# A change to a kernel

A Trainium2 kernel in Tile for eight cores. Each change is traced through the code before it is run; then its result is given, and at the end why.

## The inputs

From the reference program:

~~~python
D_MODEL = 2048
BATCH = 1
SEQ = 256
DEPTH = 2
CHUNK = 64
N_MIXERS = 2
N_LAYERS_A = (DEPTH + 1) // 2
N_LAYERS_B = DEPTH // 2
FOX_HEADS = 16
FOX_HEAD_DIM = D_MODEL // FOX_HEADS
FOX_QKV = FOX_HEADS * FOX_HEAD_DIM
FOX_IN = 3 * FOX_QKV + FOX_HEADS
FOX_Q_BLOCK = 128
FOX_FORGET_BIAS = 3.0
SWA_Q_HEADS = 32
SWA_KV_HEADS = 4
SWA_HEAD_DIM = D_MODEL // SWA_Q_HEADS
SWA_Q = SWA_Q_HEADS * SWA_HEAD_DIM
SWA_KV = SWA_KV_HEADS * SWA_HEAD_DIM
SWA_IN = SWA_Q + 2 * SWA_KV
SWA_WINDOW = 128
SWA_WIN_CHUNKS = SWA_WINDOW // CHUNK
ROPE_THETA = 10000.0
D_FF = 11 * D_MODEL // 4
CONV_WIDTH = 3
EPS = 1e-6
kernel_name = "fox_swa_sink_convglu_hybrid"
_drawn_inputs = setup_float32
def setup_float32(seed: int = 0) -> dict:
    key = jax.random.key(0)
    ks = jax.random.split(key, 17)
    def normal(k, shape, scale):
        return jax.random.normal(k, shape, jnp.float32) * scale
    out_scale = (2 * DEPTH) ** -0.5
    return {
        "x": normal(ks[0], (BATCH, SEQ, D_MODEL), 1.0),
        "attn_norm": 1.0 + normal(ks[1], (DEPTH, D_MODEL), 0.1),
        "ffn_norm": 1.0 + normal(ks[2], (DEPTH, D_MODEL), 0.1),
        "fox_w_in": normal(ks[3], (N_LAYERS_A, D_MODEL, FOX_IN), D_MODEL ** -0.5),
        "fox_f_bias": FOX_FORGET_BIAS + normal(ks[4], (N_LAYERS_A, FOX_HEADS), 0.5),
        "fox_q_norm": 1.0 + normal(ks[5], (N_LAYERS_A, FOX_HEAD_DIM), 0.1),
        "fox_k_norm": 1.0 + normal(ks[6], (N_LAYERS_A, FOX_HEAD_DIM), 0.1),
        "fox_w_out": normal(ks[7], (N_LAYERS_A, FOX_QKV, D_MODEL), FOX_QKV ** -0.5 * out_scale),
        "swa_w_in": normal(ks[8], (N_LAYERS_B, D_MODEL, SWA_IN), D_MODEL ** -0.5),
        "swa_q_norm": 1.0 + normal(ks[9], (N_LAYERS_B, SWA_HEAD_DIM), 0.1),
        "swa_k_norm": 1.0 + normal(ks[10], (N_LAYERS_B, SWA_HEAD_DIM), 0.1),
        "swa_sinks": normal(ks[11], (N_LAYERS_B, SWA_Q_HEADS), 0.5),
        "swa_w_out": normal(ks[12], (N_LAYERS_B, SWA_Q, D_MODEL), SWA_Q ** -0.5 * out_scale),
        "ffn_w_up": normal(ks[13], (DEPTH, D_MODEL, 2 * D_FF), D_MODEL ** -0.5),
        "ffn_conv_w": normal(ks[14], (DEPTH, CONV_WIDTH, D_FF), CONV_WIDTH ** -0.5),
        "ffn_conv_b": normal(ks[15], (DEPTH, D_FF), 0.02),
        "ffn_w_down": normal(ks[16], (DEPTH, D_FF, D_MODEL), D_FF ** -0.5 * out_scale),
    }
def setup_float32(seed=0):
    import zlib
    import numpy as np
    out = dict(_drawn_inputs(seed))
    spreads = {}
    factors = {'fox_q_norm': 3.259,
     'fox_k_norm': 3.726,
     'swa_q_norm': 7.133,
     'swa_k_norm': 7.045,
     'swa_sinks': 8.0,
     'ffn_conv_b': 6.973}
    for name, (base, spread) in spreads.items():
        noise = np.random.default_rng([zlib.crc32(name.encode()), seed]).standard_normal(out[name].shape)
        drawn = base * np.exp(spread * noise) if base else spread * noise
        out[name] = __import__('jax').numpy.asarray(drawn.astype(out[name].dtype))
    for name, factor in factors.items():
        out[name] = (out[name] * factor).astype(out[name].dtype)
    return out
def setup_inputs():
    return {k: jnp.asarray(v).astype(jnp.bfloat16) for k, v in setup_float32(0).items()}
~~~

## The kernel

This version passes the check below. Parts that the changes do not touch are left out, as marked.

~~~python
import numpy as np
import ml_dtypes
from concourse import mybir, bass
BF = mybir.dt.bfloat16
F16 = mybir.dt.float16
F32 = mybir.dt.float32
ACT = mybir.ActivationFunctionType
ALU = mybir.AluOpType
AX = mybir.AxisListType
EPS = 1e-6
D = 2048
NEG = -1e30
# ... lines 13 to 21 left out
def _consts():
    bf = ml_dtypes.bfloat16
    ident = np.eye(128, dtype=np.float32)
# ... lines 25 to 34 left out
    cb = np.concatenate([ident, trineg, negones, causal, swa_a, swa_b], axis=1).astype(bf)
# ... lines 36 to 42 left out
def kernel(tc, ins, outs):
# ... lines 44 to 46 left out
    cb_d = nc.inline_tensor(cb_np, name="cbf")
    cf_d = nc.inline_tensor(cf_np, name="cf32")
    groups = [list(range(8))]
    pid = nc.sync.partition_id()
    pidg = nc.gpsimd.partition_id()
    with (
        tc.sbuf_pool(name="w", bufs=1) as wp,
        tc.sbuf_pool(name="b", bufs=1) as bp,
        tc.sbuf_pool(name="t", bufs=2) as tp,
        tc.psum_pool(name="mm", bufs=5) as mmp,
        tc.psum_pool(name="sm", bufs=3) as smp,
    ):
        def scoped(label):
# ... lines 60 to 69 stand in the diff
            return smp.tile(shape, dt, name=name, tag="sm")
        o_dst = [bp.tile([128, 8, 256], BF, name=f"odst{h}") for h in range(2)]
        x_dst = [bp.tile([128, 8, 256], BF, name=f"xdst{h}") for h in range(2)]
        ag = [[bp.tile([128, 8, 256], BF, name=f"ag{h}{p}") for p in range(3)] for h in range(2)]
        s_dst = [bp.tile([128, 8, 1], F32, name=f"sdst{i}") for i in range(6)]
        shared = [t[:] for t in o_dst + x_dst + ag[0] + ag[1] + s_dst]
        cb = bp.tile([128, 896], BF, name="cb")
        ident16 = bp.tile([128, 128], F16, name="ident16")
        cf = bp.tile([128, 128], F32, name="cf")
        ident = cb[:, 0:128]
        trineg2 = cb[:, 128:384]
        trineg = cb[:, 128:256]
        causal = cb[:, 384:512]
# ... lines 83 to 89 stand in the diff
        sinkb = bp.tile([128, 4], BF, name="sinkb")
        gb = bp.tile([128, 2, 64], BF, name="gb")
        xown = bp.tile([128, 2, 256], BF, name="xown", tag="xtok0")
        ctab = bp.tile([128, 256], F32, name="ctab", tag="xtok1")
        wchain = []
        def wdma(o, i, gate=True):
            d = nc.sync.dma_start(out=o, in_=i)
            if gate and len(wchain) >= 2:
                tc.add_manual_dep(
                    d.ins, wchain[-2].ins.name,
                    mybir.DependencyInfo(mybir.DependencyClass.Sync, mybir.DependencyReason.DATA),
# ... lines 101 to 116 stand in the diff
            g.dma_start(out=xown[:], in_=ins["x"][0, :, bass.ds(pidg * 256, 256)].rearrange("(h p) f -> p h f", p=128))
            g.dma_start(out=cf[:], in_=cf_d[:, 0:128])
            g.dma_start(out=sinkb[:], in_=ins["swa_sinks"][0, bass.ds(pidg * 4, 4)].partition_broadcast(128))
            g.dma_start(out=gb[:, 0, :], in_=ins["swa_q_norm"][0, :].partition_broadcast(128))
            g.dma_start(out=gb[:, 1, :], in_=ins["swa_k_norm"][0, :].partition_broadcast(128))
            g.dma_start(out=ctab[:], in_=cf_d[:, 128:384])
        wfox = wp.tile([128, 16, 770], BF, name="wfox", tag="r1")
        fw = ins["fox_w_in"]
        for c in range(2):
            ks = slice(c * 8, c * 8 + 8)
# ... lines 127 to 133 stand in the diff
        wu = [[None] * 3 for _ in range(2)]
        wd = [None, None]
        def load_up(l):
            t0 = wp.tile([128, 16, 512], BF, name=f"wua{l}")
            t1 = wp.tile([128, 16, 512], BF, name="wub", tag="wub")
            t2 = wp.tile([128, 16, 448], BF, name="wuc", tag="wuc")
            def ld(t, o, col, n):
                for kk in range(2):
                    wdma(t[:, kk * 8:kk * 8 + 8, o:o + n], ins["ffn_w_up"][l, kk * 1024:(kk + 1) * 1024, bass.ds(pid * 704 + col, n)].rearrange("(k p) f -> p k f", p=128))
            ld(t0, 0, 0, 256)
# ... lines 144 to 151 stand in the diff
            for c, (j, ch) in enumerate(((0, 0), (1, 8), (2, 16), (3, 28), (4, 36))):
                wdma(wd[l][:, ch:ch + 8, :], src[j * 128:(j + 1) * 128])
                if j == 2:
                    s4 = src[640:704].rearrange("q (a b) f -> q a b f", b=2)
                    for b in range(2):
                        wdma(wd[l][64 * b:64 * b + 64, 24:28, :], s4[:, :, b, :])
        gconv = bp.tile([128, 6, 258], BF, name="gconv")
        nc.vector.memset(gconv[:, :, 0:2], 0.0)
        nc.vector.tensor_copy(ident16[:], ident)
        ones = bp.tile([128, 1], BF, name="ones")
        nc.vector.memset(ones[:], 1.0)
        mhalf = bp.tile([128, 8], F32, name="mhalf")
        nc.vector.memset(mhalf[:], -0.5)
        kz = [bp.tile([128, 2, 128], F16, name=f"kz{h}") for h in range(2)]
        vz = [bp.tile([128, 2, 128], BF, name=f"vz{h}") for h in range(2)]
        for h in range(2):
# ... lines 168 to 178 stand in the diff
            for t in range(6):
                n = 128 if t < 5 else 64
                nc.tensor.transpose(ps[0:n, t, :], crow[:, t * 128:t * 128 + n], ident[0:8, 0:8])
            nc.vector.tensor_copy(cprm[:, 0:5, :], ps[:, 0:5, :])
            nc.vector.tensor_copy(cprm[0:64, 5, :], ps[0:64, 5, :])
        def cw(l, j, t):
            return cprm[:, t, l * 3 + j:l * 3 + j + 1]
        def cbias(l, t):
            return cprm[:, t, 6 + l:7 + l]
        xT = wp.tile([128, 16, 256], F16, name="xT", tag="r3")
        @scoped('prep_x')
        def prep_x(h):
            hs = slice(h * 128, h * 128 + 128)
            xn = ag[h][1][:].rearrange("p r f -> p (r f)").bitcast(F16)
            ss = tp.tile([128, 1], F32, name="ssx")
            nc.scalar.activation(xn, xraw[h], ACT.Square, scale=float(D) ** -0.5, accum_out=ss[:])
            vx = tp.tile([128, 1], F32, name="vx0")
# ... lines 196 to 215 stand in the diff
            for h in range(2):
                for m in range(2):
                    nc.tensor.transpose(ps[:, m, h * 128:h * 128 + 128], xown[:, h, m * 128:m * 128 + 128], ident)
            nc.vector.tensor_copy(xres[:], ps[:])
        kT = bp.tile([128, 2, 256], F16, name="kT")
# ... lines 221 to 236 stand in the diff
            nk = 128 * (h + 1)
            ssq = tp.tile([128, 4], F32, name="ssq")
            junk = tp.tile([128, 128], BF, name="junkq")
            for i in range(4):
                nc.scalar.activation(junk[:], pq[:, i * 128:(i + 1) * 128], ACT.Square, accum_out=ssq[:, i:i + 1])
            vq = tp.tile([128, 4], F32, name="vq")
# ... lines 243 to 266 stand in the diff
            S = sm([128, 2, nk], name="S")
            for i in range(2):
                nc.tensor.matmul(S[:, i, :], lhsT=qT[:, i, :], rhs=kT[:, i, 0:nk], start=True, stop=False)
                for p in range(2):
                    if h == 1:
# ... lines 272 to 277 stand in the diff
            den = tp.tile([128, 2], F32, name="den")
            for i in range(2):
                nc.scalar.activation(P[:, i, :], S[:, i, :], ACT.Exp, bias=nm[:, i:i + 1], accum_out=den[:, i:i + 1])
            rden = tp.tile([128, 2], F32, name="rden")
            nc.vector.reciprocal(rden[:], den[:])
            for i in range(2):
                nc.vector.tensor_scalar(P[:, i, :], P[:, i, :], rden[:, i:i + 1], None, ALU.mult)
            nt = h + 1
            pp = sm([128, 2, nt, 128], F16, name="pp")
# ... lines 287 to 298 stand in the diff
        kzT = bp.tile([128, 2, 256], F16, name="kzT")
        T1 = [bp.tile([128, 5, 64], F16, name=f"T1{h}") for h in range(2)]
        T2 = [bp.tile([128, 5, 64], F16, name=f"T2{h}") for h in range(2)]
        def prep_swa():
            nc.vector.tensor_scalar(nsink[:], sinkb[:], -1.0, None, ALU.mult)
            nc.vector.tensor_scalar(gb[:, 0, :], gb[:, 0, :], 0.125, None, ALU.mult)
            for h in range(2):
                for T, c in ((T1, 0), (T2, 1)):
                    tab = ctab[:, (h * 2 + c) * 64:(h * 2 + c + 1) * 64]
                    nc.vector.tensor_tensor(T[h][:, 0:4, :], tab.unsqueeze(1).to_broadcast([128, 4, 64]), gb[:, 0, :].unsqueeze(1).to_broadcast([128, 4, 64]), ALU.mult)
                    nc.vector.tensor_tensor(T[h][:, 4, :], tab, gb[:, 1, :], ALU.mult)
        @scoped('swa_in')
        def swa_in(h, w):
            ps = mm([128, 384], name="psw")
            xd = x_dst[h][:].rearrange("p r f -> p (r f)")
# ... lines 314 to 319 stand in the diff
            nk = 128 * (h + 1)
            nt = h + 1
            sq = tp.tile([128, 320], BF, name="sq", tag="sq", bufs=1)
            nc.scalar.activation(sq[:], ps[:, 0:320], ACT.Square)
            ssq = tp.tile([128, 5], F32, name="ssq5")
            nc.vector.tensor_reduce(ssq[:], sq[:].rearrange("p (a b) -> p a b", b=64), AX.X, ALU.add)
            evx = tp.tile([128, 1], F32, name="evx")
            nc.vector.tensor_scalar(evx[:], vx, EPS, None, ALU.mult)
# ... lines 328 to 335 left out
            m2 = tp.tile([128, 5, 64], F32, name="m2", tag="m2", bufs=1)
            nc.vector.tensor_tensor(m1[:], p3, T1[h][:], ALU.mult)
            nc.vector.tensor_tensor(m2[:], p3, T2[h][:], ALU.mult)
            qr = tp.tile([128, 5, 64], F16, name="qr", tag="qr", bufs=1)
            nc.vector.tensor_tensor(qr[:, :, 0:32], m1[:, :, 0:32], m2[:, :, 32:64], ALU.subtract)
            nc.vector.tensor_tensor(qr[:, :, 32:64], m1[:, :, 32:64], m2[:, :, 0:32], ALU.add)
            for i in range(2):
                nc.vector.tensor_scalar(kz[h][:, i, i * 64:i * 64 + 64], qr[:, 4, :], rq[:, 4:5], None, ALU.mult)
            pt = sm([128, 4, 128], F16, name="pts")
# ... lines 345 to 353 stand in the diff
                S = sm([128, 2, nk], name="Ssw")
                for i in range(2):
                    nc.tensor.matmul(S[:, i, :], lhsT=qT[:, pr, :], rhs=kzT[:, i, 0:nk], start=True, stop=False)
# ... lines 357 to 362 stand in the diff
            es = tp.tile([128, 4], F32, name="es")
            nc.vector.tensor_tensor(es[:], nm[:], nsink[:], ALU.subtract)
            nc.scalar.activation(es[:], es[:], ACT.Exp)
            P = tp.tile([128, 4, nk], F16, name="Psw", tag="P", bufs=1)
            den = tp.tile([128, 4], F32, name="den4")
            for i in range(4):
                nc.scalar.activation(P[:, i, :], Ss[i // 2][:, i % 2, :], ACT.Exp, bias=nm[:, i:i + 1], scale=rq[:, i:i + 1], accum_out=den[:, i:i + 1])
            nc.vector.tensor_tensor(den[:], den[:], es[:], ALU.add)
            rden = tp.tile([128, 4], F32, name="rden4")
            nc.vector.reciprocal(rden[:], den[:])
            for i in range(4):
                nc.vector.tensor_scalar(P[:, i, :], P[:, i, :], rden[:, i:i + 1], None, ALU.mult)
            pp = sm([128, 4, nt, 128], F16, name="pps")
# ... lines 376 to 381 stand in the diff
            po = sm([128, 2, 128], name="pos")
            for pr in range(2):
                n = 0
                for i in range(2):
# ... lines 386 to 391 stand in the diff
        @scoped('out_proj')
        def out_proj(h, w):
            hs = slice(h * 128, h * 128 + 128)
            ps = mm([128, 2, 128], name="pso")
            od = o_dst[h][:].rearrange("p r f -> p (r f)")
            for m in range(2):
# ... lines 398 to 416 stand in the diff
            rx = tp.tile([128, 1], F32, name="rx")
            nc.gpsimd.tensor_tensor(rx[:], vx[:], mhalf[:, 0:1], ALU.pow)
            return vx, rx
        @scoped('bcast_r')
        def bcast_r(rx):
            ps = sm([128, 128], name="prb")
            nc.tensor.matmul(ps[:], lhsT=rx[:].to_broadcast([128, 128]), rhs=identf, start=True, stop=True)
            rb = tp.tile([128, 128], F32, name="rb")
            rbh = tp.tile([128, 128], F32, name="rbh")
# ... lines 426 to 464 stand in the diff
                for i in range(4 if half else 8):
                    yield p, (2 * i if half else i), q * 128, c0 + i
# ... lines 467 to 490 stand in the diff
            xtok[h] = bp.tile([128, 256], F32, name=f"xtok{h}", tag=f"xtok{h}")
            ps = sm([128, 2, 128], name="pxt")
# ... lines 493 to 498 stand in the diff
                s = sems.pop()
                n = cc.remote_dma_broadcast_einops(dst[:], src, remote_sem=s, repeat="R p f -> S p R f")
# ... lines 501 to 572 stand in the diff
~~~

## The check

Each version is built for the chip and then run in the instruction-level simulator with its race detector on. The run must end, and the outputs must be finite and agree with the reference within bounds. A version can fail by a data race, a semaphore race, a deadlock, NaN or inf, wrong values, a read of memory that it has not written, or a refusal by the build. The simulator fills memory that was never written with NaN and refuses most reads of bytes that still belong to an earlier tile. Tile gives a tile its slot at its first write; tiles of one tag take their slots in the order in which the code first writes them, while other ready work may be reordered; a deadlock over slots is found when the kernel is built. The race detector takes semaphore waits and drains, with what follows from them, as order. Queue order serves between TensorE's matmuls and transposes, except in the row-tile case below; on another engine it does not order a compute instruction's write after an earlier compute instruction's read, whatever the distance. It also counts as data races, when nothing orders them, two engines on one PSUM bank and 32-partition quadrant, reads included; two matmuls from different row tiles of one tiling mode into one bank and quadrant; and two Pool instructions in which different Q7 cores both read or both write the same 16 partitions, the cores being counted from each operand's start partition. A wait on an engine's compute instruction covers its earlier compute instructions. Most reads of SBUF or PSUM bytes last written under another tensor's name are refused, padding included.

## Change 1, to the kernel above

~~~diff
--- before.py
+++ after.py
@@ -60,10 +60,34 @@
             def deco(f):
                 def g(*a):
                     t = "".join(str(v) for v in a if isinstance(v, int))
-                    with nc.named_scope(f"{label}_{t}"):
-                        return f(*a)
+                    it = f(*a)
+                    while True:
+                        with nc.named_scope(f"{label}_{t}"):
+                            try:
+                                v = next(it)
+                            except StopIteration as e:
+                                return e.value
+                        yield v
                 return g
             return deco
+        def run(it):
+            while True:
+                try:
+                    next(it)
+                except StopIteration as e:
+                    return e.value
+        def weave(main, side):
+            done = [False, False]
+            val = [None, None]
+            while not all(done):
+                for i, it in enumerate((main, side)):
+                    if not done[i]:
+                        try:
+                            next(it)
+                        except StopIteration as e:
+                            done[i] = True
+                            val[i] = e.value
+            return val
         def mm(shape, dt=F32, name="mmt"):
             return mmp.tile(shape, dt, name=name, tag="mm")
         def sm(shape, dt=F32, name="smt"):
@@ -83,7 +107,7 @@
         swam = [cb[:, 512:640], cb[:, 640:896]]
         identf = cf[:, 0:128]
         xraw = [ag[h][0][:].rearrange("p r f -> p (r f)") for h in range(2)]
-        rows = bp.tile([26, 128], BF, name="rows")
+        rows = bp.tile([16, 128], BF, name="rows")
         crow = bp.tile([8, 704], BF, name="crow")
         fb = bp.tile([128, 2], BF, name="fb")
         nsink = bp.tile([128, 4], F32, name="nsink")
@@ -101,16 +125,18 @@
                     reason="pace",
                 )
             wchain.append(d)
+        g = nc.gpsimd
+        nc.scalar.dma_start(out=cb[:, 0:128], in_=cb_d[:, 0:128])
         nc.sync.dma_start(out=xraw[0], in_=ins["x"][0, 0:128, :])
-        nc.scalar.dma_start(out=cb[:], in_=cb_d[:, :])
+        nc.scalar.dma_start(out=rows[0:16, :], in_=ins["attn_norm"][0, :].rearrange("(a b) -> a b", b=128))
         nc.sync.dma_start(out=xraw[1], in_=ins["x"][0, 128:256, :])
-        g = nc.gpsimd
-        g.dma_start(out=rows[0:16, :], in_=ins["attn_norm"][0, :].rearrange("(a b) -> a b", b=128))
-        g.dma_start(out=rows[24:25, :], in_=ins["fox_q_norm"][0:1, :])
-        g.dma_start(out=rows[25:26, :], in_=ins["fox_k_norm"][0:1, :])
+        orow = bp.tile([10, 128], BF, name="orow")
         for i, nm in enumerate(("attn_norm", "ffn_norm")):
-            g.dma_start(out=rows[16 + 4 * i:20 + 4 * i, :], in_=ins[nm][:, bass.ds(pidg * 256, 256)].rearrange("l (a b) -> l a b", b=128))
+            g.dma_start(out=orow[4 * i:4 * i + 4, :], in_=ins[nm][:, bass.ds(pidg * 256, 256)].rearrange("l (a b) -> l a b", b=128))
+        g.dma_start(out=orow[8:9, :], in_=ins["fox_q_norm"][0:1, :])
+        g.dma_start(out=orow[9:10, :], in_=ins["fox_k_norm"][0:1, :])
         g.dma_start(out=fb[:], in_=ins["fox_f_bias"][0, bass.ds(pidg * 2, 2)].partition_broadcast(128))
+        g.dma_start(out=cb[:, 128:896], in_=cb_d[:, 128:896])
         def late_loads():
             g.dma_start(out=crow[0:6, :], in_=ins["ffn_conv_w"].rearrange("l j f -> (l j) f"))
             g.dma_start(out=crow[6:8, :], in_=ins["ffn_conv_b"][:, :])
@@ -127,7 +153,7 @@
             rs = slice(c * 1024, (c + 1) * 1024)
             for q in range(3):
                 wdma(wfox[:, ks, q * 256:(q + 1) * 256], fw[0, rs, bass.ds(pid * 256 + q * 2048, 256)].rearrange("(k p) f -> p k f", p=128), gate=False)
-            if c == 1:
+            if c == 0:
                 nc.sync.dma_start(out=wfox[:, :, 768:770], in_=fw[0, :, bass.ds(pid * 2 + 6144, 2)].rearrange("(k p) f -> p k f", p=128), allow_slow_non_contiguous=True)
         wo = [wp.tile([128, 16, 256], BF, name=f"wo{l}", tag="r2") for l in range(1)]
         wdma(wo[0][:], ins["fox_w_out"][0].rearrange("(k p) f -> p k f", p=128))
@@ -144,8 +170,9 @@
             ld(t0, 256, 5632, 256)
             ld(t1, 0, 256, 448)
             ld(t2, 0, 5632 + 256, 448)
-            nc.vector.tensor_copy(t1[:, :, 448:512], t2[:, :, 384:448])
             wu[l] = [t0, t1, t2]
+        def half_tile(l):
+            nc.vector.tensor_copy(wu[l][1][:, :, 448:512], wu[l][2][:, :, 384:448])
         def load_down(l):
             wd[l] = wp.tile([128, 44, 256], BF, name=f"wd{l}", **({"tag": "r1"} if l else {}))
             src = ins["ffn_w_down"][l].rearrange("(r q) f -> q r f", q=704)
@@ -168,11 +195,16 @@
             nc.vector.memset(kz[h][:], 0.0)
             nc.vector.memset(vz[h][:], 0.0)
         prm = bp.tile([128, 26], F32, name="prm")
-        prm_ps = sm([128, 26], BF, name="prmps")
-        nc.tensor.transpose(prm_ps[:], rows[:, :], ident[0:26, 0:26])
-        nc.vector.tensor_copy(prm[:], prm_ps[:])
         gqk = bp.tile([128, 1], F32, name="gqk")
-        nc.vector.scalar_tensor_tensor(gqk[:], prm[:, 24:25], 128.0 ** -0.5, prm[:, 25:26], ALU.mult, ALU.mult)
+        def prep_attn_norm():
+            prm_ps = sm([128, 16], BF, name="prmps")
+            nc.tensor.transpose(prm_ps[:], rows[:, :], ident[0:16, 0:16])
+            nc.vector.tensor_copy(prm[:, 0:16], prm_ps[:])
+        def prep_own_norm():
+            ps = sm([128, 10], BF, name="prmps2")
+            nc.tensor.transpose(ps[:], orow[:, :], ident[0:10, 0:10])
+            nc.vector.tensor_copy(prm[:, 16:26], ps[:])
+            nc.vector.scalar_tensor_tensor(gqk[:], prm[:, 24:25], 128.0 ** -0.5, prm[:, 25:26], ALU.mult, ALU.mult)
         cprm = bp.tile([128, 6, 8], F32, name="cprm")
         def prep_conv():
             ps = sm([128, 6, 8], BF, name="cprmps")
@@ -196,20 +228,20 @@
             nc.vector.tensor_scalar(vx[:], ss[:], EPS, None, ALU.add)
             rx = tp.tile([128, 1], F32, name="rx0")
             nc.gpsimd.tensor_tensor(rx[:], vx[:], mhalf[:, 0:1], ALU.pow)
+            yield
+            pss = []
             for b in range(2):
                 nc.vector.tensor_scalar(xn[:, b * 1024:(b + 1) * 1024], xraw[h][:, b * 1024:(b + 1) * 1024], rx[:], None, ALU.mult)
                 ps = mm([128, 8, 128], F16, name="xtp")
                 for k in range(8):
                     kk = b * 8 + k
                     nc.tensor.transpose(ps[:, k, :], xn[:, kk * 128:(kk + 1) * 128], ident16[:])
-                if b == 0:
-                    nc.vector.tensor_tensor(xT[:, b * 8:b * 8 + 8, hs], ps[:], prm[:, b * 8:b * 8 + 8].unsqueeze(2).to_broadcast([128, 8, 128]), ALU.mult)
-                else:
-                    for k in range(8):
-                        nc.scalar.activation(xT[:, 8 + k, hs], ps[:, k, :], ACT.Copy, scale=prm[:, 8 + k:9 + k])
-        prep_x(0)
-        prep_x(1)
-        late_loads()
+                pss.append(ps)
+            if h == 0:
+                prep_attn_norm()
+            nc.vector.tensor_tensor(xT[:, 0:8, hs], pss[0][:], prm[:, 0:8].unsqueeze(2).to_broadcast([128, 8, 128]), ALU.mult)
+            for k in range(8):
+                nc.scalar.activation(xT[:, 8 + k, hs], pss[1][:, k, :], ACT.Copy, scale=prm[:, 8 + k:9 + k])
         xres = bp.tile([128, 2, 256], F32, name="xres")
         def prep_res():
             ps = sm([128, 2, 256], BF, name="xrp")
@@ -221,16 +253,36 @@
         vfox = [bp.tile([128, 256], BF, name=f"vfox{h}") for h in range(2)]
         fhl = [bp.tile([128, 2, 2], BF, name=f"fhl{h}") for h in range(2)]
         @scoped('fox_in')
-        def fox_in():
-            pq = [mm([128, 512], name="pq") for _ in range(2)]
-            pv = [mm([128, 258], name="pv") for _ in range(2)]
-            for c in range(2):
-                for h in range(2):
-                    hs = slice(h * 128, h * 128 + 128)
-                    for k in range(c * 8, c * 8 + 8):
-                        nc.tensor.matmul(pq[h][:], lhsT=xT[:, k, hs], rhs=wfox[:, k, 0:512], start=(k == 0), stop=(k == 15))
-                        nc.tensor.matmul(pv[h][:], lhsT=xT[:, k, hs], rhs=wfox[:, k, 512:770], start=(k == 0), stop=(k == 15))
+        def fox_in(h):
+            pq = mm([128, 512], name="pq")
+            pv = mm([128, 256], name="pv")
+            hs = slice(h * 128, h * 128 + 128)
+            for k in range(16):
+                nc.tensor.matmul(pq[:], lhsT=xT[:, k, hs], rhs=wfox[:, k, 0:512], start=(k == 0), stop=(k == 15))
+                nc.tensor.matmul(pv[:], lhsT=xT[:, k, hs], rhs=wfox[:, k, 512:768], start=(k == 0), stop=(k == 15))
+                if k % 4 == 3 and k < 15:
+                    yield
             return pq, pv
+        @scoped('fox_gate')
+        def fox_gate():
+            pf = sm([128, 2, 2], name="pf")
+            for h in range(2):
+                for k in range(16):
+                    nc.tensor.matmul(pf[:, h, :], lhsT=xT[:, k, h * 128:h * 128 + 128], rhs=wfox[:, k, 768:770], start=(k == 0), stop=(k == 15))
+            z = tp.tile([128, 2, 2], F32, name="z")
+            nc.vector.tensor_tensor(z[:], pf[:], fb[:].unsqueeze(1).to_broadcast([128, 2, 2]), ALU.add)
+            az = tp.tile([128, 2, 2], F32, name="az")
+            nc.scalar.activation(az[:], z[:], ACT.Abs)
+            ez = tp.tile([128, 2, 2], F32, name="ez")
+            nc.scalar.activation(ez[:], az[:], ACT.Exp, scale=-1.0)
+            lz = tp.tile([128, 2, 2], F32, name="lz")
+            nc.scalar.activation(lz[:], ez[:], ACT.Ln, bias=1.0)
+            yield
+            lf = tp.tile([128, 2, 2], F32, name="lf")
+            nc.vector.scalar_tensor_tensor(lf[:], z[:], 0.0, lz[:], ALU.min, ALU.subtract)
+            for h in range(2):
+                nc.vector.tensor_copy(fhl[h][:, 0, :], lf[:, h, :])
+                nc.vector.tensor_tensor(fhl[h][:, 1, :], lf[:, h, :], fhl[h][:, 0, :], ALU.subtract)
         @scoped('fox_attn')
         def fox_attn(h, pq, pv):
             hs = slice(h * 128, h * 128 + 128)
@@ -243,24 +295,13 @@
             nc.vector.tensor_scalar(vq[:], ssq[:], 1.0 / 128, EPS, ALU.mult, ALU.add)
             rq = tp.tile([128, 4], F32, name="rq")
             nc.gpsimd.tensor_tensor(rq[:], vq[:], mhalf[:, 0:4], ALU.pow)
-            z = tp.tile([128, 2], F32, name="z")
-            nc.vector.tensor_tensor(z[:], pv[:, 256:258], fb[:], ALU.add)
-            az = tp.tile([128, 2], F32, name="az")
-            nc.scalar.activation(az[:], z[:], ACT.Abs)
-            ez = tp.tile([128, 2], F32, name="ez")
-            nc.scalar.activation(ez[:], az[:], ACT.Exp, scale=-1.0)
-            lz = tp.tile([128, 2], F32, name="lz")
-            nc.scalar.activation(lz[:], ez[:], ACT.Ln, bias=1.0)
-            lf = tp.tile([128, 2], F32, name="lf")
-            nc.vector.scalar_tensor_tensor(lf[:], z[:], 0.0, lz[:], ALU.min, ALU.subtract)
-            nc.vector.tensor_copy(fhl[h][:, 0, :], lf[:])
-            nc.vector.tensor_tensor(fhl[h][:, 1, :], lf[:], fhl[h][:, 0, :], ALU.subtract)
             nc.scalar.activation(vfox[h][:], pv[:, 0:256], ACT.Copy)
             qkn = tp.tile([128, 4, 128], F16, name="qkn", tag="m1", bufs=1)
             nc.vector.tensor_tensor(qkn[:], pq[:].rearrange("p (a b) -> p a b", b=128), rq[:].unsqueeze(2).to_broadcast([128, 4, 128]), ALU.mult)
             pt = sm([128, 4, 128], F16, name="pt")
             for i in range(4):
                 nc.tensor.transpose(pt[:, i, :], qkn[:, i, :], ident16[:])
+            yield
             qT = tp.tile([128, 2, 128], F16, name="qT")
             nc.vector.tensor_scalar(qT[:], pt[:, 0:2, :], gqk[:], None, ALU.mult)
             nc.scalar.activation(kT[:, :, hs], pt[:, 2:4, :], ACT.Copy)
@@ -272,6 +313,7 @@
                         nc.tensor.matmul(S[:, i, :], lhsT=fhl[0][:, p, i:i + 1].to_broadcast([128, 128]), rhs=trineg2, start=False, stop=False)
                     nc.tensor.matmul(S[:, i, nk - 128:nk], lhsT=fhl[h][:, p, i:i + 1].to_broadcast([128, 128]), rhs=trineg, start=False, stop=False)
                 nc.tensor.matmul(S[:, i, nk - 128:nk], lhsT=ident, rhs=causal, start=False, stop=True)
+            yield
             nm = tp.tile([128, 2], F32, name="nm")
             nc.vector.tensor_reduce(nm[:], S[:], AX.X, ALU.max, negate=True)
             P = tp.tile([128, 2, nk], F16, name="P", tag="P", bufs=1)
@@ -287,12 +329,14 @@
             for i in range(2):
                 for t in range(nt):
                     nc.tensor.transpose(pp[:, i, t, :], P[:, i, t * 128:(t + 1) * 128], ident16[:])
+            yield
             PT = tp.tile([128, 2, nt, 128], F16, name="PT", tag="PT", bufs=1)
             nc.vector.tensor_copy(PT[:], pp[:])
             po = sm([128, 2, 128], name="po")
             for i in range(2):
                 for t in range(nt):
                     nc.tensor.matmul(po[:, i, :], lhsT=vfox[t][:, i * 128:(i + 1) * 128], rhs=PT[:, i, t, :], start=(t == 0), stop=(t == nt - 1))
+            yield
             osend = tp.tile([128, 256], BF, name="osend")
             nc.vector.tensor_copy(osend[:], po[:].rearrange("p a b -> p (a b)"))
             return osend
@@ -314,6 +358,7 @@
             for k in range(16):
                 nc.tensor.matmul(ps[:], lhsT=xd[:, k * 128:(k + 1) * 128], rhs=w[:, k, :], start=(k == 0), stop=(k == 15))
             return ps
+            yield
         @scoped('swa_attn')
         def swa_attn(h, ps, vx, rx):
             hs = slice(h * 128, h * 128 + 128)
@@ -345,9 +390,11 @@
             for i in range(2):
                 nc.tensor.transpose(pt[:, i, :], qr[:, 2 * i:2 * i + 2, :].rearrange("p a b -> p (a b)"), ident16[:])
                 nc.tensor.transpose(pt[:, 2 + i, :], kz[h][:, i, :], ident16[:])
+            yield
             qT = tp.tile([128, 2, 128], F16, name="qTs", tag="qT")
             nc.vector.tensor_copy(qT[:], pt[:, 0:2, :])
             nc.scalar.activation(kzT[:, :, hs], pt[:, 2:4, :], ACT.Copy)
+            yield
             mx = tp.tile([128, 4], F32, name="mx")
             Ss = []
             for pr in range(2):
@@ -357,6 +404,7 @@
                     nc.tensor.matmul(S[:, i, :], lhsT=ident, rhs=swam[h], start=False, stop=True)
                 nc.vector.tensor_reduce(mx[:, 2 * pr:2 * pr + 2], S[:], AX.X, ALU.max)
                 Ss.append(S)
+            yield
             nm = tp.tile([128, 4], F32, name="nm4")
             nc.vector.scalar_tensor_tensor(nm[:], mx[:], -1.0, rq[:, 0:4], ALU.mult, ALU.mult)
             nc.vector.tensor_tensor(nm[:], nm[:], nsink[:], ALU.min)
@@ -376,6 +424,7 @@
             for i in range(4):
                 for t in range(nt):
                     nc.tensor.transpose(pp[:, i, t, :], P[:, i, t * 128:(t + 1) * 128], ident16[:])
+            yield
             PT = tp.tile([128, 4, nt, 128], F16, name="PTs", tag="PT", bufs=1)
             nc.vector.tensor_copy(PT[:, 0:2], pp[:, 0:2])
             nc.scalar.activation(PT[:, 2:4], pp[:, 2:4], ACT.Copy)
@@ -386,6 +435,7 @@
                     for t in range(nt):
                         nc.tensor.matmul(po[:, pr, :], lhsT=vz[t][:, i, :], rhs=PT[:, 2 * pr + i, t, :], start=(n == 0), stop=(n == 2 * nt - 1))
                         n += 1
+            yield
             osend = tp.tile([128, 256], BF, name="osend")
             nc.vector.tensor_copy(osend[:], po[:].rearrange("p a b -> p (a b)"))
             return osend
@@ -398,19 +448,22 @@
                 for k in range(16):
                     nc.tensor.matmul(ps[:, m, :], lhsT=w[:, k, m * 128:(m + 1) * 128], rhs=od[:, k * 128:(k + 1) * 128], start=(k == 0), stop=(k == 15))
             nc.vector.tensor_tensor(xres[:, :, hs], xres[:, :, hs], ps[:], ALU.add)
-        @scoped('make_msg')
-        def make_msg(h, gc):
+            yield
+        @scoped('send_x')
+        def send_x(h, gc, i):
             hs = slice(h * 128, h * 128 + 128)
             msg = tp.tile([128, 2, 128], BF, name="msg")
             nc.vector.tensor_tensor(msg[:], xres[:, :, hs], prm[:, gc:gc + 2].unsqueeze(2).to_broadcast([128, 2, 128]), ALU.mult)
             sq = tp.tile([128, 2, 128], BF, name="sqm")
             nc.scalar.activation(sq[:], xres[:, :, hs], ACT.Square, scale=float(D) ** -0.5)
+            gather(x_dst[h], flat(msg))
+            yield
             ps = sm([128, 1], name="pss")
             for m in range(2):
                 nc.tensor.matmul(ps[:], lhsT=sq[:, m, :], rhs=ones[:], start=(m == 0), stop=(m == 1))
             ssm = tp.tile([128, 1], F32, name="ssm")
             nc.vector.tensor_scalar(ssm[:], ps[:], EPS / 8, None, ALU.add)
-            return msg, ssm
+            gather(s_dst[i], ssm[:])
         def recv_stat(i):
             vx = tp.tile([128, 1], F32, name="vx")
             nc.vector.tensor_reduce(vx[:], s_dst[i][:].rearrange("p r f -> p (r f)"), AX.X, ALU.add)
@@ -426,39 +479,61 @@
             nc.scalar.activation(rb[:], ps[:], ACT.Copy)
             nc.scalar.activation(rbh[:], ps[:], ACT.Copy, scale=0.5)
             return rb, rbh
-        @scoped('up_mm')
-        def up_mm(l, h, j):
+            yield
+        @scoped('up')
+        def up(l, h, i):
+            JS = (0, 1, 2, 5, 3, 4)
             xd = x_dst[h][:].rearrange("p r f -> p (r f)")
-            ps = mm([128, 2, 128], name="psu")
-            for q in range(2 if j < 5 else 1):
-                if j < 2:
-                    w, o = wu[l][0], q * 256 + j * 128
+            s = h * 128
+            prev = [None]
+            act = None
+            def tail():
+                if prev[0] is None:
+                    return
+                j, n, th, y, u, dst, ps = prev[0]
+                prev[0] = None
+                z = tp.tile([128, 128], BF, name="zz")
+                nc.vector.scalar_tensor_tensor(z[0:n, :], th[0:n, :], 1.0, y[0:n, :], ALU.add, ALU.mult)
+                nc.vector.tensor_tensor(dst[0:n, 0, :], z[0:n, :], u[0:n, :], ALU.mult)
+                if j == 5:
+                    nc.vector.tensor_copy(dst[64:128, 0, :], dst[0:64, 0, :])
+            for idx, j in enumerate(JS):
+                if j == 5 and h == 0:
+                    half_tile(l)
+                ps = mm([128, 2, 128], name="psu")
+                for q in range(2 if j < 5 else 1):
+                    if j < 2:
+                        w, o = wu[l][0], q * 256 + j * 128
+                    else:
+                        w, o = wu[l][1 + q], (j - 2) * 128
+                    for k in range(16):
+                        nc.tensor.matmul(ps[:, q, :], lhsT=w[:, k, o:o + 128], rhs=xd[:, k * 128:(k + 1) * 128], start=(k == 0), stop=(k == 15))
+                if idx == 0:
+                    vx, rx = recv_stat(i)
+                    rb, rbh = run(bcast_r(rx))
+                yield
+                if idx % 2 == 0:
+                    act = tp.tile([128, 2, 128], BF, name="actsend")
+                n = 128 if j < 5 else 64
+                nc.vector.tensor_tensor(gconv[0:n, j, 2 + s:130 + s], ps[0:n, 0, :], rb[0:n, :], ALU.mult)
+                y = tp.tile([128, 128], BF, name="y", bufs=3)
+                nc.scalar.activation(y[0:n, :], gconv[0:n, j, 2 + s:130 + s], ACT.Identity, scale=cw(l, 2, j)[0:n], bias=cbias(l, j)[0:n])
+                u = tp.tile([128, 128], BF, name="u", bufs=3)
+                if j < 5:
+                    nc.vector.tensor_tensor(u[:], ps[:, 1, :], rbh[:], ALU.mult)
                 else:
-                    w, o = wu[l][1 + q], (j - 2) * 128
-                for k in range(16):
-                    nc.tensor.matmul(ps[:, q, :], lhsT=w[:, k, o:o + 128], rhs=xd[:, k * 128:(k + 1) * 128], start=(k == 0), stop=(k == 15))
-            return ps
-        @scoped('up_post')
-        def up_post(l, h, j, ps, rb, rbh, dst):
-            n = 128 if j < 5 else 64
-            s = h * 128
-            nc.vector.tensor_tensor(gconv[0:n, j, 2 + s:130 + s], ps[0:n, 0, :], rb[0:n, :], ALU.mult)
-            y = tp.tile([128, 128], BF, name="y", bufs=3)
-            nc.scalar.activation(y[0:n, :], gconv[0:n, j, 2 + s:130 + s], ACT.Identity, scale=cw(l, 2, j)[0:n], bias=cbias(l, j)[0:n])
-            nc.vector.scalar_tensor_tensor(y[0:n, :], gconv[0:n, j, 1 + s:129 + s], cw(l, 1, j)[0:n], y[0:n, :], ALU.mult, ALU.add)
-            nc.vector.scalar_tensor_tensor(y[0:n, :], gconv[0:n, j, s:128 + s], cw(l, 0, j)[0:n], y[0:n, :], ALU.mult, ALU.add)
-            th = tp.tile([128, 128], BF, name="th")
-            nc.scalar.activation(th[0:n, :], y[0:n, :], ACT.Tanh, scale=0.5)
-            u = tp.tile([128, 128], BF, name="u")
-            if j < 5:
-                nc.vector.tensor_tensor(u[:], ps[:, 1, :], rbh[:], ALU.mult)
-            else:
-                nc.vector.tensor_tensor(u[0:64, :], ps[64:128, 0, :], rbh[64:128, :], ALU.mult)
-            z = tp.tile([128, 128], BF, name="zz")
-            nc.vector.scalar_tensor_tensor(z[0:n, :], th[0:n, :], 1.0, y[0:n, :], ALU.add, ALU.mult)
-            nc.vector.tensor_tensor(dst[0:n, :], z[0:n, :], u[0:n, :], ALU.mult)
-            if j == 5:
-                nc.vector.tensor_copy(dst[64:128, :], dst[0:64, :])
+                    nc.vector.tensor_tensor(u[0:64, :], ps[64:128, 0, :], rbh[64:128, :], ALU.mult)
+                tail()
+                if idx % 2 == 0 and idx:
+                    gather(ag[h][idx // 2 - 1], flat(pact))
+                nc.vector.scalar_tensor_tensor(y[0:n, :], gconv[0:n, j, 1 + s:129 + s], cw(l, 1, j)[0:n], y[0:n, :], ALU.mult, ALU.add)
+                nc.vector.scalar_tensor_tensor(y[0:n, :], gconv[0:n, j, s:128 + s], cw(l, 0, j)[0:n], y[0:n, :], ALU.mult, ALU.add)
+                th = tp.tile([128, 128], BF, name="th")
+                nc.scalar.activation(th[0:n, :], y[0:n, :], ACT.Tanh, scale=0.5)
+                prev[0] = (j, n, th, y, u, act[:, idx % 2:idx % 2 + 1, :], ps)
+                pact = act
+            tail()
+            gather(ag[h][2], flat(pact))
         DCH = [(0, 0, 0, 0), (0, 1, 8, 0), (1, 0, 16, 0), (1, 1, 24, 1), (2, 0, 28, 0), (2, 1, 36, 0)]
         def dchunks():
             for p, q, c0, half in DCH:
@@ -467,24 +542,31 @@
         @scoped('pack')
         def pack(h):
             t = ag[h][1][64:128].rearrange("p (a b) f -> p a b f", b=2)
+            yield
             nc.vector.tensor_copy(t[:, :, 0, 128:256], t[:, :, 1, 128:256])
         @scoped('down0')
         def down0(h):
             hs = slice(h * 128, h * 128 + 128)
             ps = [sm([128, 128], name="psd") for _ in range(2)]
+            run(pack(h))
             for n, (p, r, o, c) in enumerate(dchunks()):
                 for m in range(2):
                     nc.tensor.matmul(ps[m][:], lhsT=wd[0][:, c, m * 128:(m + 1) * 128], rhs=ag[h][p][:, r, o:o + 128], start=(n == 0), stop=(n == 43))
+                if n in (11, 23, 35):
+                    yield
             for m in range(2):
                 nc.vector.tensor_tensor(xres[:, m, hs], xres[:, m, hs], ps[m][:], ALU.add)
         @scoped('down1')
         def down1(h):
             ps = mm([128, 256], name="psd1")
+            run(pack(h))
             for n, (p, r, o, c) in enumerate(dchunks()):
                 nc.tensor.matmul(ps[:], lhsT=ag[h][p][:, r, o:o + 128], rhs=wd[1][:, c, :], start=(n == 0), stop=(n == 43))
             y = tp.tile([128, 256], BF, name="yout")
             nc.vector.tensor_tensor(y[:], ps[:], xtok[h][:], ALU.add)
-            return y
+            gather(x_dst[h], y[:])
+            yield
+            yield
         xtok = [None, None]
         @scoped('make_xtok')
         def make_xtok(h):
@@ -493,6 +575,7 @@
             for m in range(2):
                 nc.tensor.transpose(ps[:, m, :], xres[:, m, h * 128:h * 128 + 128], identf)
             nc.vector.tensor_copy(xtok[h][:], ps[:].rearrange("p a b -> p (a b)"))
+            yield
         with tc.collective(replica_groups=groups, shared_outs=shared, sems=30) as cc:
             sems = list(cc.sems)
             def gather(dst, src):
@@ -501,72 +584,103 @@
                 cc.wait_inc(s, n, acquire=[dst[:]])
             def flat(t):
                 return t[:].rearrange("p a b -> p (a b)")
-            def send_x(h, gc, i):
-                msg, ssm = make_msg(h, gc)
-                gather(x_dst[h], flat(msg))
-                gather(s_dst[i], ssm[:])
-            def ffn(l, h, rr):
-                rb, rbh = bcast_r(rr)
-                for p, js in enumerate(((0, 1), (2, 5), (3, 4))):
-                    act = tp.tile([128, 256], BF, name="actsend")
-                    for q, j in enumerate(js):
-                        ps = up_mm(l, h, j)
-                        up_post(l, h, j, ps, rb, rbh, act[:, q * 128:(q + 1) * 128])
-                    gather(ag[h][p], act[:])
-                    if p == 1:
-                        pack(h)
-            pq, pv = fox_in()
-            load_up(0)
-            oA = fox_attn(0, pq[0], pv[0])
-            gather(o_dst[0], oA[:])
-            oB = fox_attn(1, pq[1], pv[1])
-            gather(o_dst[1], oB[:])
-            load_down(0)
-            prep_res()
-            prep_conv()
-            out_proj(0, wo[0])
-            send_x(0, 20, 0)
-            out_proj(1, wo[0])
-            send_x(1, 20, 1)
-            wswa = wp.tile([128, 16, 384], BF, name="wswa", tag="r3")
-            sw = ins["swa_w_in"]
-            wdma(wswa[:, :, 0:256], sw[0, :, bass.ds(pid * 256, 256)].rearrange("(k p) f -> p k f", p=128))
-            for q in range(2):
-                wdma(wswa[:, :, 256 + q * 64:320 + q * 64], sw[0, :, bass.ds((pid // 2) * 64 + 2048 + q * 256, 64)].rearrange("(k p) f -> p k f", p=128))
-            vxA, rxA = recv_stat(0)
-            ffn(0, 0, rxA)
-            wo.append(wp.tile([128, 16, 256], BF, name="wo1", tag="r2"))
-            wdma(wo[1][:], ins["swa_w_out"][0].rearrange("(k p) f -> p k f", p=128))
-            load_up(1)
-            load_down(1)
-            prep_swa()
-            down0(0)
-            send_x(0, 18, 2)
-            vxB, rxB = recv_stat(1)
-            ffn(0, 1, rxB)
-            vx, rx = recv_stat(2)
-            ps = swa_in(0, wswa)
-            oA = swa_attn(0, ps, vx[:], rx[:])
-            gather(o_dst[0], oA[:])
-            down0(1)
-            send_x(1, 18, 3)
-            out_proj(0, wo[1])
-            send_x(0, 22, 4)
-            vx, rx = recv_stat(3)
-            ps = swa_in(1, wswa)
-            oB = swa_attn(1, ps, vx[:], rx[:])
-            gather(o_dst[1], oB[:])
-            make_xtok(0)
-            vxA, rxA = recv_stat(4)
-            ffn(1, 0, rxA)
-            out_proj(1, wo[1])
-            send_x(1, 22, 5)
-            make_xtok(1)
-            vxB, rxB = recv_stat(5)
-            yA = down1(0)
-            gather(x_dst[0], yA[:])
-            ffn(1, 1, rxB)
-            nc.sync.dma_start(out=out[0, 0:128, :], in_=x_dst[0][:].rearrange("p r f -> p (r f)"))
-            yB = down1(1)
-            gather(x_dst[1], yB[:])
-            nc.sync.dma_start(out=out[0, 128:256, :], in_=x_dst[1][:].rearrange("p r f -> p (r f)"))
+            def fox_attn_s(h, pq, pv):
+                o = yield from fox_attn(h, pq, pv)
+                gather(o_dst[h], o[:])
+            def swa_attn_s(h, ps, vx, rx):
+                o = yield from swa_attn(h, ps, vx, rx)
+                gather(o_dst[h], o[:])
+            def steps(it, n):
+                for _ in range(n):
+                    try:
+                        next(it)
+                    except StopIteration:
+                        return
+            with tc.manual_schedule():
+                a = prep_x(0)
+                b = prep_x(1)
+                next(a)
+                next(b)
+                run(a)
+                run(b)
+                late_loads()
+                pqA, pvA = run(fox_in(0))
+                prep_own_norm()
+                gt = fox_gate()
+                next(gt)
+                fB = fox_in(1)
+                aA = fox_attn_s(0, pqA, pvA)
+                next(fB)
+                run(gt)
+                next(aA)
+                next(fB)
+                next(aA)
+                next(fB)
+                pqB, pvB = run(fB)
+                next(aA)
+                prep_res()
+                prep_conv()
+                run(aA)
+                load_up(0)
+                load_down(0)
+                aB = fox_attn_s(1, pqB, pvB)
+                next(aB)
+                next(aB)
+                run(out_proj(0, wo[0]))
+                xA = send_x(0, 20, 0)
+                next(xA)
+                next(aB)
+                run(aB)
+                run(xA)
+                uA = up(0, 0, 0)
+                steps(uA, 2)
+                run(out_proj(1, wo[0]))
+                xB = send_x(1, 20, 1)
+                next(xB)
+                next(uA)
+                run(xB)
+                wswa = wp.tile([128, 16, 384], BF, name="wswa", tag="r3")
+                sw = ins["swa_w_in"]
+                wdma(wswa[:, :, 0:256], sw[0, :, bass.ds(pid * 256, 256)].rearrange("(k p) f -> p k f", p=128))
+                for q in range(2):
+                    wdma(wswa[:, :, 256 + q * 64:320 + q * 64], sw[0, :, bass.ds((pid // 2) * 64 + 2048 + q * 256, 64)].rearrange("(k p) f -> p k f", p=128))
+                prep_swa()
+                run(uA)
+                wo.append(wp.tile([128, 16, 256], BF, name="wo1", tag="r2"))
+                wdma(wo[1][:], ins["swa_w_out"][0].rearrange("(k p) f -> p k f", p=128))
+                uB = up(0, 1, 1)
+                steps(uB, 2)
+                run(down0(0))
+                xA = send_x(0, 18, 2)
+                next(xA)
+                next(uB)
+                run(xA)
+                run(uB)
+                load_up(1)
+                load_down(1)
+                vx, rx = recv_stat(2)
+                ps = run(swa_in(0, wswa))
+                aA = swa_attn_s(0, ps, vx[:], rx[:])
+                weave(down0(1), aA)
+                xB = send_x(1, 18, 3)
+                run(xB)
+                vx, rx = recv_stat(3)
+                run(out_proj(0, wo[1]))
+                xA = send_x(0, 22, 4)
+                next(xA)
+                ps = run(swa_in(1, wswa))
+                run(xA)
+                run(make_xtok(0))
+                aB = swa_attn_s(1, ps, vx[:], rx[:])
+                uA = up(1, 0, 4)
+                weave(uA, aB)
+                run(out_proj(1, wo[1]))
+                xB = send_x(1, 22, 5)
+                run(xB)
+                run(make_xtok(1))
+                uB = up(1, 1, 5)
+                run(uB)
+                run(down1(0))
+                nc.sync.dma_start(out=out[0, 0:128, :], in_=x_dst[0][:].rearrange("p r f -> p (r f)"))
+                run(down1(1))
+                nc.sync.dma_start(out=out[0, 128:256, :], in_=x_dst[1][:].rearrange("p r f -> p (r f)"))
~~~

### Trace

1. The diff in order:
   - `scoped` now returns a generator; `run` and `weave` are new.
   - `rows` shrinks to 16 partitions; `orow` [10,128] is new; the `cb` load is split at column 128.
   - The 2-column gate load moves to `c == 0`.
   - `half_tile` leaves `load_up` and is called in `up` at j=5, h=0.
   - `prm` is filled by `prep_attn_norm` (columns 0:16) and `prep_own_norm` (16:26), each with one "sm" tile.
   - `prep_x` gains a yield and holds two "mm" tiles.
   - `fox_in` is per half; `fox_gate` takes one "sm" tile `pf`.
   - `fox_attn`, `swa_attn`, `down0`, `down1` and `pack` gain yields.
   - `send_x` sends before its statistic.
   - `up_mm`, `up_post` and `ffn` become `up`, with a deferred `tail`.
   - The driver runs in `tc.manual_schedule()` with explicit interleaving.

2. Norm parameters. `orow` rows 0:4 hold attn_norm (l, a), 4:8 ffn_norm, 8 and 9 the q and k norms. Transposed into `prm[:, 16:26]`, they give 18 = attn layer 1, 20 = ffn layer 0, 22 = ffn layer 1, 24 and 25 = q and k. The calls use 20, 18, 22 and `gqk` uses 24 and 25. Each column is written before its reader: `prep_attn_norm()` runs in `run(a)` before the multiply, and `prep_own_norm()` before the second `next(aA)`, which reads `gqk`. The matrices `ident[0:16, 0:16]` and `ident[0:10, 0:10]` match the partition counts, and columns 0:128 of `cb` arrive by the first DMA.

3. Does `fox_gate` damage its accumulation? `pf` [128,2,2] holds two groups in one bank. The h=0 chain ends at k=15 before h=1 starts with `start=True`. The Trainium skill's PSUM page says that such a start clears written-bits over the bank and leaves data in place, so the finished h=0 sums survive. Closed.

4. `up` by hand. JS = (0,1,2,5,3,4). idx 0 allocates `act`; idx 1 fills its second half at `tail()` during idx 2. There, `gather(ag[h][0], flat(pact))` comes after `tail()`, and `pact` still names the old tile, since `pact = act` runs at the end of the trip. idx 4 sends (2,5) to `ag[h][1]`; the trailing `tail()` and gather send (3,4) to `ag[h][2]`. The next `th` is written after `tail()` has read the old one; `y` and `u` have two live at once against `bufs=3`. The j=5 columns are 384:512 of `wu[l][1]`, with 448:512 written by `half_tile` before the matmul at h=0. This holds.

5. Semaphores. Gathers: `o_dst` 4, `send_x` 6×2 = 12, `ag` 4×3 = 12, `down1` 2; the sum is 30, equal to `sems=30`. Can a remote write reach `x_dst[0]` while `up(0,0,0)` still reads it? A peer's `send_x(0, 18, 2)` follows its `down0(0)`, which needs this core's `ag[0][2]`, sent after all of this core's `up` matmuls. The same chain holds for `o_dst` and `ag`.

6. "mm" slots, five. Four `xtp` tiles finish in `prep_x`. Then `pqA, pvA, pqB, pvB` are live together: 4. Later at most one pending `psu` and one `pso` or `psw` coexist, with `swa_in(1)`'s `psw` beside one `psu` in the last weave. No shortage.

7. "sm" slots, three, in the Fox part. `prmps`, `prmps2` and `pf` are each read promptly. `fox_attn` takes `pt`, `S`, `pp`, `po`, each after the earlier one is read: `PT` is copied from `pp` before `po` is written, and the Exp reads `S` before `pp`. `prep_res` and `prep_conv` run while only `pp` is live, and release their tiles at once. Then `pss` and `prb` are single. `run(down0(0))` holds two `psd` tiles to its end with no other tile requested. This part fits.

8. `weave(down0(1), aA)`: do three slots suffice? `down0` makes `ps = [sm([128, 128], name="psd") for _ in range(2)]`. Both are written from n=0 and read only by the closing `xres` adds after n=43. It yields at `if n in (11, 23, 35)`, so it finishes on its fourth `next`. The `run(pack(h))` inside consumes its own yield.
   - Trip 1: `down0` runs n=0..11 and takes two slots. `aA` runs to its first yield, writing `pts` into the third slot.
   - Trip 2: `down0` runs n=12..23. `aA` copies `pts` to `qT` and `kzT`, freeing the third slot, and yields.
   - Trip 3: `down0` runs n=24..35. `aA` enters `for pr in range(2)`: pr=0 writes `Ssw` into the third slot; `Ss.append(S)` keeps it for `nc.scalar.activation(P[:, i, :], Ss[i // 2][:, i % 2, :], ACT.Exp, ...)`, which stands after the next yield. pr=1 writes a second `Ssw`, and no slot is free.
   - Trip 4 would run n=36..43 and the adds that free `psd`, and then the Exp that frees the first `Ssw`.

9. Could an omitted line move that count? The lines left out within `swa_attn` are unchanged and came from a function that returned `osend` directly, so they contain no yields. The printed yields fix `aA`'s third step as the S loop. Each `sm` tile takes its own slot of the shared tag "sm", however small.

10. Which instruction frees a slot for the second `Ssw`? Either `psd` needs TensorE matmuls n=36..43 and then the VectorE adds; the first `Ssw` needs the Exp, whose bias `nm` needs `mx` from both S tiles. So the second route depends on the blocked tile itself. The first depends on TensorE instructions written after the blocked matmul. Under `tc.manual_schedule()`, read as keeping the written order, the blocked matmul stands ahead of n=36 on the same queue. The Trainium skill's TensorE page says that matmuls start in program order, with only weight loads pulled ahead. A cycle of waits follows. Only a scheduler that still hoisted n=36..43 would escape it.

11. The last weave, `weave(uA, aB)`: `prb` is read inside `bcast_r`, then `aB` uses one `pts`, two `Ssw`, `pps` and `pos` in turn, three slots at most. `vx` from `recv_stat(3)` and `recv_stat(4)` occupy the two `vx` slots, and `aB` still finds its own. No second fault appears.

12. Weighing: data paths, semaphores and parameter layout hold. The "sm" tag needs four live tiles in trip 3 of `weave(down0(1), aA)` against `bufs=3`, independent of data and timing once the written order is kept. The forecast is a deadlock over slots, found when the kernel is built; the doubt is whether the manual schedule leaves any reordering.

Verdict before the run: it deadlocks (chance of passing: 12 in 100).

### Result

The version was refused by the build.

~~~text
ValueError: Not enough space for pool "t" with 20.375 kb per partition, max_allocated=0 in MemoryType.SB. There was 19.875 kb per partition left
Pool allocated at kernel.py:63
~~~

## Trying a fix

The message asks 20.375 kb per partition for pool "t" and finds 19.875 kb left: 0.5 kb, or 512 bytes, short. Two new lines add it. `orow` [10,128] BF puts 256 bytes into pool "b", lowering what is left; `bufs=3` on `u` adds a third 256-byte buffer to "t". A repair has to free 512 bytes. The statistic's `sq`, named "sqm", is [128,2,128] BF in two buffers of 512 bytes. Every `send_x` finishes before the next starts, so one buffer serves, and both additions stay. The build stopped before the fault of steps 8 and 10: `down0` holds two "sm" slots while the second `Ssw` is needed. Its `psd` tiles belong in "mm", where only `psw` or one `psu` is live beside them.

~~~diff
--- before.py
+++ after.py
@@ -455,5 +455,5 @@
             msg = tp.tile([128, 2, 128], BF, name="msg")
             nc.vector.tensor_tensor(msg[:], xres[:, :, hs], prm[:, gc:gc + 2].unsqueeze(2).to_broadcast([128, 2, 128]), ALU.mult)
-            sq = tp.tile([128, 2, 128], BF, name="sqm")
+            sq = tp.tile([128, 2, 128], BF, name="sqm", bufs=1)
             nc.scalar.activation(sq[:], xres[:, :, hs], ACT.Square, scale=float(D) ** -0.5)
             gather(x_dst[h], flat(msg))
@@ -548,5 +548,5 @@
         def down0(h):
             hs = slice(h * 128, h * 128 + 128)
-            ps = [sm([128, 128], name="psd") for _ in range(2)]
+            ps = [mm([128, 128], name="psd") for _ in range(2)]
             run(pack(h))
             for n, (p, r, o, c) in enumerate(dchunks()):
~~~

Pool "t" falls by 512 bytes to 19.875 kb, which equals what is left, with no margin. A single "sqm" is always read by its two matmuls before another `send_x` writes it. "mm" peaks at three live tiles around `down0`, against five, and "sm" then needs at most two in the first weave. The risk is an exact-fit allocation, or another ordering fault that the refused build hid; the count itself looks firm. Chance of passing: 72 in 100.

The patched version passed the check.

The run confirms that the 512 bytes freed by one "sqm" buffer suffice. It does not show the deadlock that the try calls a fault, since no version with the `sqm` hunk but without the `psd` hunk was run; the patched version was not run on a chip. The patch cures the refusal. It gives up `sq`'s second buffer, and `psd` now takes "mm" slots. Dropping `u`'s `bufs=3` and giving "junkq" one buffer would free as much.

## Why change 1 failed

A pool has to fit in what the other pools leave of each partition, and every tile tag takes its bytes per partition times its copies. The allocator reserves them on all partitions, so cutting `rows` from 26 to 16 frees nothing. Before the change, two copies of `u` and no `orow` let everything fit: pool "t" needed 20.125 KiB and exactly that was left, if the small `z` to `lf` tiles stay within their 32-byte padding.

On a chip. The build refuses this version, so no program exists and nothing reaches a chip.

The trace in hindsight. No step added up SBUF. Step 1 names `orow` as new but gives it no bytes. Step 4 quotes `bufs=3` only to count live copies, never noticing that the printed old line was `u = tp.tile([128, 128], BF, name="u")`. It was assumed that SBUF had room.

The Trainium skill's SBUF page gives about 208 KiB usable per partition. The tiles of "w" and "b" take about 188 KiB of it, so only about 20 KiB remained for "t", close enough to require a sum in bytes.

Steps 8 to 10 found four "sm" tiles wanted against three slots during `weave(down0(1), aA)`. The count holds on the printed lines, but no run shows that deadlock; the space refusal was reported instead. The patched version does not have it: `psd` there comes from `mm`. Step 12 was wrong to rank it first.

To carry over. When a change adds an SBUF tile or raises `bufs` in a kernel whose pools nearly fill the partition, add up bytes per partition times copies; fewer partitions in a tile return nothing.
